# A change to a kernel

A Trainium2 kernel in raw Bass. Each change is traced through the code before it is run; then its result is given, and at the end why.

## The inputs

From the reference program:

~~~python
D_MODEL = 1024
BATCH = 1
SEQ = 256
DEPTH = 2
N_A_LAYERS = DEPTH // 2
N_B_LAYERS = DEPTH - N_A_LAYERS
FOX_HEADS = 16
FOX_HEAD_DIM = D_MODEL // FOX_HEADS
FOX_WIDTH = FOX_HEADS * FOX_HEAD_DIM
FOX_IN_COLS = 3 * FOX_WIDTH + FOX_HEADS
MLA_HEADS = 8
QK_NOPE_DIM = 128
QK_ROPE_DIM = 64
V_HEAD_DIM = 128
Q_LORA_RANK = 384
KV_LORA_RANK = 256
ROPE_BASE = 10000.0
D_FF = 4 * D_MODEL
Q_BLOCK = 128
EPS = 1e-6
N_MIXERS = 2
GLA_HEADS = 4
GLA_KEY_DIM = D_MODEL // 2
GLA_VAL_DIM = D_MODEL
GLA_HEAD_K = GLA_KEY_DIM // GLA_HEADS
GLA_HEAD_V = GLA_VAL_DIM // GLA_HEADS
GLA_GATE_RANK = 16
GLA_GATE_TAU = 16.0
GLA_CHUNK = 64
GLA_IN_DIM = 2 * GLA_KEY_DIM + 2 * GLA_VAL_DIM + GLA_GATE_RANK
SC_WIDTH = D_MODEL
CONV_WIDTH = 3
D_FF_2 = ((8 * D_MODEL // 3 + 255) // 256) * 256
N_GLA = (DEPTH + 1) // 2
N_SC = DEPTH // 2
RMS_EPS = 1e-6
_drawn_inputs = setup_inputs
def setup_inputs(seed=0):
    out = dict(first_inputs(seed))
    for name, value in second_inputs(seed + 1).items():
        if name != "x":
            out[name + "_2"] = value
    return out
def setup_inputs(seed=0):
    import zlib
    import numpy as np
    out = dict(_drawn_inputs(seed))
    spreads = {}
    factors = {'kv_norm_g': 7.687,
     'mla_kv_a_norm_g': 7.947,
     'mla_q_a_norm_g': 8.0,
     'norm_ffn_g_2': 4.701,
     'gla_head_norm_g_2': 8.0,
     'final_norm_g_2': 2.861}
    for name, (base, spread) in spreads.items():
        noise = np.random.default_rng([zlib.crc32(name.encode()), seed]).standard_normal(out[name].shape)
        drawn = base * np.exp(spread * noise) if base else spread * noise
        out[name] = __import__('jax').numpy.asarray(drawn.astype(out[name].dtype))
    for name, factor in factors.items():
        out[name] = (out[name] * factor).astype(out[name].dtype)
    return out
~~~

## The kernel

This version passes the check below. Parts that the changes do not touch are left out, as marked.

~~~python
from contextlib import ExitStack
import numpy as np
import concourse.bass as bass
from concourse import mybir
F32 = mybir.dt.float32
F32R = mybir.dt.float32r
U32 = mybir.dt.uint32
ALU = mybir.AluOpType
ACT = mybir.ActivationFunctionType
ds = bass.ds
P = 128
T = 256
TT = T // P
D = 1024
KD = D // P
EPS = 1e-6
FOX_H, FOX_DH = 16, 64
MLA_H, NOPE, ROPE, VDIM = 8, 128, 64, 128
# ... lines 19 to 22 left out
GLA_H, GLA_DK, GLA_DV, GLA_C = 4, 128, 256, 64
# ... lines 24 to 28 left out
CW = 256
CHUNK = KD * CW
W_HALF = CHUNK // 2 + 64
RAW_SLOTS = 4
W_SLOTS = 2
AHEAD = 3
FOX_LAG = 8
FOX_T = 14
# ... lines 37 to 42 stand in the diff
          ("CU0", 22), ("CD0", 16), ("SI", 12), ("SO", 4), ("CU1", 22), ("CD1", 16)]
C0 = {}
N_CHUNKS = 0
for _name, _n in STAGES:
    C0[_name] = N_CHUNKS
    N_CHUNKS += _n
VEC = {}
N_VEC = 0
for _name, _n in [("mix0", 8), ("ffn0", 8), ("kv", 8), ("mix1", 8), ("ffn1", 8), ("final1", 8), ("mix2", 8),
# ... lines 52 to 55 left out
VEC["x1"] = N_VEC
VEC["final1_sq"] = N_VEC + KD
CON = {}
# ... lines 59 to 64 left out
def shape_constants():
    con = np.zeros((P, N_CON), np.float32)
    at = lambda name, n: con[:, CON[name]:CON[name] + n]
    i = np.arange(P)
    at("ones", 128)[:] = 1.0
    at("ident", 128)[:] = np.eye(P)
    at("mask", 256)[:, 128:] = np.where(i[None, :] <= i[:, None], 0.0, MASKED)
    same = (i[:, None] // GLA_C) == (i[None, :] // GLA_C)
    upto = i[:, None] <= i[None, :]
    at("tri_chunk", 128)[:] = np.where(same & upto, 1.0 / GATE_TAU, 0.0)
    at("tile_mask", 128)[:] = np.where(upto, 1.0, 0.0)
    inv = (1.0 / (np.float32(10000.0) ** (np.arange(0, ROPE, 2, dtype=np.float32) / np.float32(ROPE)))).astype(np.float32)
    ang = np.arange(T, dtype=np.float32)[:, None] * inv[None, :]
    at("cos", 256)[:] = np.tile(np.cos(ang).T, (4, 1))
    at("sin", 256)[:] = np.tile(np.sin(ang).T, (4, 1)) * np.where(i % ROPE < ROPE // 2, -1.0, 1.0)[:, None]
    for h in range(FOX_H):
        at("pick", FOX_H)[[64 * (h % 2) + h, 64 * (h % 2) + 32 + h], h] = 1.0
    at("head_row", 3 * 32 + P)[:, 3 * 32] = 1.0
    return con
def build(nc, io):
    ctx = ExitStack()
    with ctx:
        used = [16512]
        def sb(name, shape, dt=F32, at=None):
            n = int(np.prod(shape[1:])) * 4
            if at is None:
                at = used[0]
                used[0] += (n + 31) // 32 * 32
            return nc.alloc_sbuf_tensor_at(name, shape, dt, offset=at)
        def split_tiles(name, n, past):
            start = used[0]
            used[0] += (past // 32 * 32 - start) % 256
            skip = past % 32 // 4
            return sb(name, [P, skip + n * 2 * T], F32R)[:, skip:].rearrange("p (n s t) -> p n s t", s=2, t=T)
        def bank(name):
            return ctx.enter_context(nc.psum_tensor(name, [P, 512], F32))
# ... lines 101 to 108 stand in the diff
        vec = sb("vec", [P, N_VEC + 2 * KD])
        con = sb("con", [P, N_CON])
        ssq = sb("ssq", [P, T])
        sqt = sb("sqt", [P, T])
        ssq_x1 = sb("ssq_x1", [P, T])
        sqt_x1 = sb("sqt_x1", [P, T])
        var = sb("var", [P, T + TT])
        var_x1 = sb("var_x1", [P, T + TT])
        std = sb("std", [P, T + TT])
        rstd = sb("rstd", [P, 3, T + TT])
        tmp = sb("tmp", [P, 4, T])
# ... lines 120 to 130 left out
        f_q = sb("f_q", [P, KD, T])
        f_k = sb("f_k", [P, KD, T])
# ... lines 133 to 176 left out
        g_aT = sb("g_aT", [GATE_ROWS, T])
# ... lines 178 to 221 left out
        w_lo_ready = sem("w_lo_ready")
        half_done = sem("half_done")
        act_evac = sem("act_evac")
        dve_evac = sem("dve_evac")
# ... lines 226 to 259 left out
        transposed = sem("transposed")
        probsT_ready = sem("probsT_ready")
        pv_done = sem("pv_done")
        gate_step = sem("gate_step")
        key_done = sem("key_done")
        cum_ready = sem("cum_ready")
        half_turned = [sem(f"half_turned{n}") for n in range(5)]
        rope_step = sem("rope_step")
        rope_cos = sem("rope_cos")
        rope_sin = sem("rope_sin")
        sel_ready = sem("sel_ready")
        gla_pe = sem("gla_pe")
        gla_act = sem("gla_act")
        gla_dve = sem("gla_dve")
        head_sq = sem("head_sq")
        head_gated = sem("head_gated")
        last_sq = sem("last_sq")
        out_gained = sem("out_gained")
        sc_ready = sem("sc_ready")
        dve_own = sem("dve_own")
        out_landed = sem("out_landed")
        STRAIGHT = (0, 0, 0)
        def halves_before(c, j, it=STRAIGHT):
            return 2 * c + j + 2 * it[1] * it[0]
        DE, AE = {}, {}
        n_d = n_a = 0
        for name, d, a in [("FG", 0, 1), ("FQA", 4, 0), ("FQB", 12, 0), ("FV", 0, 8), ("FO", 8, 0), ("U0", 0, 32), ("D0", 8, 0),
                           ("KVQ", 1, 0), ("KB", 8, 0), ("QR", 4, 0), ("QA", 4, 0), ("VB", 0, 4), ("QN", 4, 0), ("MO", 8, 0), ("U1", 0, 32),
                           ("D1", 8, 0), ("GA", 1, 0), ("GQK", 8, 0), ("GV", 0, 8), ("GG", 8, 0), ("GO", 8, 0),
# ... lines 289 to 291 left out
        AT = {}
        n_t = 0
        for name, n in [("x", 8), ("fctx", 8), ("FO", 8), ("U0", 32), ("D0", 16), ("lat", 5), ("mctx", 8), ("MO", 8),
                        ("U1", 32), ("x1", 8), ("gla", 8), ("GO", 8), ("CU0", 22), ("CD0", 8), ("sc", 8), ("SO", 8),
                        ("CU1", 22)]:
            AT[name] = n_t
# ... lines 298 to 303 left out
        RT = {"D0": 0, "D1": 8, "x1": 16}
# ... lines 305 to 307 left out
        for name, n in [("FG", 1), ("FQA", 4), ("FQB", 12), ("FV", 8), ("FPV", 8), ("FO", 8), ("U0", 32), ("D0", 2), ("KVQ", 6), ("KB", 8),
                        ("QR", 4), ("QA", 4), ("VB", 4), ("QN", 4), ("MPV", 8), ("MO", 8), ("U1", 32), ("D1", 2), ("GA", 1), ("GQK", 8),
# ... lines 310 to 313 left out
        def bank_of(stage, n):
            return gemm[(TURN[stage] + n) % 4]
# ... lines 316 to 325 left out
        def tmp_of(k):
            return (tmp, tmp2)[k // 4][:, k % 4, :]
# ... lines 328 to 330 left out
        NORMS = {}
        n_t = 0
        for n, (name, tiles, tok, feats) in enumerate(
                [("mix0", 0, True, D), ("ffn0", 8, False, D), ("mix1", 8, True, D), ("kv_a", 2, True, KVLORA),
                 ("q_a", 3, True, QLORA), ("ffn1", 8, False, D), ("final1", 8, True, D), ("mix2", 0, True, D),
# ... lines 336 to 339 left out
        def sums_before(name):
            n, _, tiles_before, _, _ = NORMS[name]
            return tiles_before + n - 1 - (n > NORMS["mix2"][0])
        def out_bank(t, e):
            return (score[t], (trans, gemm[(TURN["CD1"] + 2) % 4])[t])[e]
        def out_half(t, e):
            at = 4 * t + 2 * e
# ... lines 347 to 351 left out
        def rstd_of(name):
            return rstd[:, NORMS[name][0] % 3, :]
# ... lines 354 to 368 left out
        def first_half(h):
            at = h % 2 * (CHUNK // 2)
# ... lines 371 to 382 left out
        def split_half(t, c, j):
            kind, nk = kind_of(c)
            w = 1 if kind == "narrow" and j else HALF[kind]
            at = j * W_HALF + shift_of(c)
            return t[:, c % W_SLOTS, at:at + nk * w].rearrange("p (k n) -> p k n", k=nk)
# ... lines 388 to 392 left out
        def _(sp):
            def load(c, dst, src, it=STRAIGHT):
                if c >= RAW_SLOTS:
                    sp.wait_ge(w_lo_ready, halves_before(c - RAW_SLOTS + 1, 0, it))
# ... lines 397 to 468 left out
            sp.wait_ge(w_lo_ready, halves_before(c + 2 - RAW_SLOTS + 1, 0))
# ... lines 470 to 475 left out
            for stage, w, heads, cols in (("KB", wkvb, slice(0, 8), slice(0, NOPE)), ("QR", wqb, slice(0, 8), slice(NOPE, NOPE + ROPE)),
# ... lines 477 to 480 left out
                sp.wait_ge(w_lo_ready, halves_before(c - RAW_SLOTS + 1, 0))
# ... lines 482 to 505 left out
        def _(pool):
            zeroed = [0]
            def zero(name):
                n, tiles, before, _, _ = NORMS[name]
                pool.wait_ge(stat_done, n)
                nc.gpsimd.memset(ssq[:], 0.0).then_inc(pool_sum, 1)
            def add(name, m, tile, i=0, step=0):
                n, tiles, before, _, _ = NORMS[name]
# ... lines 514 to 517 left out
                nc.gpsimd.tensor_tensor(ssq[:], ssq[:], sqt[:], ALU.add).then_inc(pool_sum, 1)
            def latent(name, m, tile):
                pool.wait_ge(lat_squared, tile + 1)
                pool.wait_ge(pool_sum, sums_before(name) + 1 + m)
                nc.gpsimd.tensor_tensor(ssq[:], ssq[:], tmp_of(tile), ALU.add).then_inc(pool_sum, 1)
# ... lines 523 to 527 left out
            def gate(stage):
# ... lines 529 to 534 left out
                def low(t, i):
                    y = tmp[:, 2 + t % 2, :]
                    hi, lo = (hid[:, t, k, :] if isinstance(i, int) else hid[:, ds(4 * i + t, 1), k, :] for k in range(2))
                    pool.wait_ge(act_hi_ready, AT[stage] + t + 1 + 4 * i)
                    nc.gpsimd.tensor_tensor(lo, y, hi.bitcast(F32), ALU.subtract).then_inc(act_ready, 1)
# ... lines 540 to 550 left out
            with pool.Fori(0, 4) as i:
                for j in range(2):
                    pool.wait_ge(x_squared, 1 + j + 2 * i)
                    pool.wait_ge(pool_sum, sums + 1 + j + 2 * i)
                    nc.gpsimd.tensor_tensor(ssq[:], ssq[:], tmp2[:, 2 * j, :], ALU.add).then_inc(pool_sum, 1)
# ... lines 556 to 576 left out
            with pool.Fori(0, 4) as i:
                for j in range(2):
                    pool.wait_ge(x1_squared, 4 * i + 2 * j + 2)
                    pool.wait_ge(x1_sum, 1 + j + 2 * i)
                    nc.gpsimd.tensor_tensor(ssq_x1[:], ssq_x1[:], tmp2[:, 2 * j + 1, :], ALU.add).then_inc(x1_sum, 1)
                    pool.wait_ge(pool_sum, sums + 1 + j + 2 * i)
                    nc.gpsimd.tensor_tensor(ssq[:], ssq[:], tmp2[:, 2 * j, :], ALU.add).then_inc(pool_sum, 1)
            pool.wait_ge(dve_evac, DE["GQK"] + 1)
            nc.gpsimd.memset(g_sT[:], 0.0).then_inc(gla_zeroed, 1)
            for h in range(GLA_H):
                pool.wait_ge(gla_act, 15 + 4 * h)
                nc.gpsimd.tensor_tensor(tmp_of(2 * h), tmp_of(2 * h), tmp_of(2 * h + 1), ALU.add).then_inc(head_sq, 1)
            for m in range(KD - 1):
# ... lines 590 to 598 left out
        def _(pe):
# ... lines 600 to 606 left out
            def split_ready(c, j, it=STRAIGHT):
                pe.wait_ge(w_lo_ready, halves_before(c, j, it) + 1)
            def feature_block(ps, c, j, act, k0=0, col=0, start=True, stop=True, tiles=None, rows=P, ahead_of=None):
                wh, wl = split_half(w_hi, c, j), split_half(w_lo, c, j)
                nk, cols = kind_of(c)[1], slice(col, col + rows)
                last = None
                for k in range(nk):
                    if ahead_of is not None and ahead_of[0] == k:
                        ahead_of[1]()
                    if tiles is not None:
                        pe.wait_ge(act_ready, tiles[k] if isinstance(tiles, list) else tiles + k + 1)
                    nc.tensor.matmul(ps, wh[:, k, cols], act[:, k0 + k, 0, :], start=start and k == 0, stop=False)
                    nc.tensor.matmul(ps, wh[:, k, cols], act[:, k0 + k, 1, :], start=False, stop=False)
                    last = nc.tensor.matmul(ps, wl[:, k, cols], act[:, k0 + k, 0, :], start=False,
# ... lines 621 to 626 stand in the diff
                return nc.tensor.matmul(ps, wl, act[:, k, 0, :], start=False, stop=k == KD - 1)
            def two_blocks(blocks, act, arrived, early):
                for ps, c, j, rows, _ in blocks:
                    split_ready(c, j)
                    for k in range(early):
                        pe.wait_ge(act_ready, arrived(k))
                        tile_products(ps, c, j, act, k, rows)
                for k in range(early, KD):
                    pe.wait_ge(act_ready, arrived(k))
                    for ps, c, j, rows, halves in blocks:
                        last = tile_products(ps, c, j, act, k, rows)
                        if k == KD - 1:
                            last.then_inc(half_done, halves)
            def token_block(ps, wh, wl, t, act):
                tok = slice(t * P, (t + 1) * P)
# ... lines 642 to 647 left out
            def stat(name):
                n, tiles, _, tok, _ = NORMS[name]
                if name == "mix2":
                    pe.wait_ge(x1_sum, 1 + KD)
# ... lines 652 to 660 left out
                if name == "final2":
                    for t in range(TT):
                        cols, col = slice(t * P, (t + 1) * P), slice(T + t, T + t + 1)
                        nc.tensor.matmul(to[:, col], sums[:, cols], ones[:, 0:1], start=t == 0, stop=False)
                    pe.wait_ge(last_sq, 1)
                    for t in range(TT):
                        cols, col = slice(t * P, (t + 1) * P), slice(T + t, T + t + 1)
# ... lines 668 to 677 left out
            def plain(stage, act, tiles, evac, base, nch=4, first=0, early=0):
                if early:
                    two_blocks([(take_bank(stage, n, (evac, base + n + 1))[:, 0:T], C0[stage], n, P, 1) for n in range(2)],
                               act, lambda k: tiles + k + 1, early)
                for n in range(2 if early else first, 2 * nch):
# ... lines 683 to 685 left out
                    feature_block(ps[:, 0:T], c, j, act, tiles=tiles if n == 0 else None).then_inc(half_done, 1)
            def token_half(stage, n, act, evac, base):
                c, t = C0[stage] + n // 2, n % 2
                split_ready(c, 1)
                def both_halves(w):
                    at = shift_of(c)
                    v = w[:, c % W_SLOTS, :].rearrange("p (j m) -> p j m", j=2)[:, :, at:at + CHUNK // 2]
                    v = v.rearrange("p j (k n) -> p j k n", k=KD)
# ... lines 694 to 696 left out
                if t == 1:
                    last.then_inc(half_done, 2)
            def first_out(stage, ctx, n, tiles):
                ps = misc if n == 0 else gemm[(TURN[stage] + n) % 4]
                for k in tiles:
                    pe.wait_ge(act_ready, AT[ctx] + k + 1)
                    last = tile_products(ps[:, 0:T], C0[stage], n, act_b, k)
                if tiles[-1] == KD - 1:
                    last.then_inc(half_done, 1)
# ... lines 706 to 712 left out
            def up(stage, tiles, norm):
                b0 = TURN[stage]
                before = list(freed)
                with pe.Fori(0, 4) as i:
                    it = (i, 4, 8)
                    for n in range(8):
# ... lines 719 to 724 left out
                        feature_block(gemm[b][:, 0:T], c, j, act_a, tiles=tiles if n == 0 else None).then_inc(half_done, 1)
# ... lines 726 to 728 left out
            def down(stage, tiles):
                b0 = TURN[stage]
                before = list(freed)
                with pe.Fori(0, 4) as i:
                    it = (i, 4, 2)
                    for cc in range(4):
                        c = C0[stage] + cc
                        for j in range(2):
# ... lines 737 to 741 left out
                            feature_block(gemm[b][:, 0:T], c, j, hid, k0=8 * cc,
                                          start=cc == 0, stop=cc == 3,
                                          tiles=tiles + 8 * cc if j == 0 else None).then_inc(half_done, 1)
                for j in range(2):
                    freed[(b0 + j) % 4] = (dve_evac, DE[stage] + 6 + j + 1)
            def conv_up(stage, tiles, norm):
                b0 = TURN[stage]
                before = list(freed)
                def body(n, it, i):
# ... lines 751 to 757 left out
                    feature_block(gemm[b][:, 0:T], c, j, act_a, tiles=tiles if n == 0 else None).then_inc(half_done, 1)
# ... lines 759 to 767 left out
            def conv_down(stage, tiles):
                b0 = TURN[stage]
                before = list(freed)
                def body(cc, it, i):
                    c = C0[stage] + cc
                    k0 = sum(CD_K[:cc % 4])
                    for j in range(2):
# ... lines 775 to 779 left out
                        feature_block(gemm[b][:, 0:T], c, j, hid, k0=k0,
                                      start=cc % 4 == 0, stop=cc % 4 == 3,
                                      tiles=tiles + k0 if j == 0 else None).then_inc(half_done, 1)
# ... lines 783 to 798 left out
            def fox_gates():
# ... lines 800 to 802 left out
                feature_block(ps[0:FOX_H, 0:T], c, 0, act_a, tiles=AT["x"], rows=FOX_H).then_inc(half_done, 2)
# ... lines 804 to 850 left out
            for s in range(26):
                if s < 16:
# ... lines 853 to 860 left out
                    feature_block(ps[:, 0:T], c, j, act_a, ahead_of=between).then_inc(half_done, 1)
# ... lines 862 to 883 left out
            opening = [take_bank("KVQ", n, lat_done(n))[:, 0:T] for n in range(2)]
            for n, tiles in ((0, range(7)), (1, range(4)), (0, (7,)), (1, range(4, 8))):
                split_ready(c, n)
                for k in tiles:
                    pe.wait_ge(act_ready, AT["D0"] + 2 * k + 1)
                    last = tile_products(opening[n], c, n, act_b, k)
                if tiles[-1] == KD - 1:
                    last.then_inc(half_done, 1)
                    if n == 0:
                        stat("mix1")
            for n, act in ((2, act_a), (3, act_a), (4, act_b), (5, act_a)):
# ... lines 895 to 897 left out
                feature_block(ps[:, 0:T], c + n // 2, n % 2, act, tiles=tiles).then_inc(half_done, 1)
                if n == 3:
                    stat("kv_a")
            pe.wait_ge(act_ready, AT["lat"] + 2)
            for j in range(2):
                split_ready(C0["KB"], j)
                for n in range(4 * j, 4 * j + 4):
                    ps = take_bank("KB", n, (dve_evac, DE["KB"] + n + 1))
                    last = feature_block(ps[:, 0:T], C0["KB"], j, m_act, col=(n % 4) * P)
                    last.then_inc(*((key_done, 1) if n % 4 < 3 else (half_done, 1)))
                    if n == 3:
                        stat("q_a")
            pe.wait_ge(act_ready, AT["lat"] + 5)
            def q_half(stage, j):
# ... lines 912 to 916 left out
                last.then_inc(half_done, 1)
            def v_half(j):
                split_ready(C0["VB"], j)
                wh, wl = split_half(w_hi, C0["VB"], j), split_half(w_lo, C0["VB"], j)
# ... lines 921 to 923 left out
                last.then_inc(half_done, 1)
            def mla_scores(h):
# ... lines 926 to 928 left out
                blocks = ((0, slice(0, 128), 128), (1, slice(128, 384), 256))
                for q, cols, keys in blocks:
# ... lines 931 to 933 left out
                for q, cols, keys in blocks:
                    for e in range(2):
                        r = slice(64 * e, 64 * e + 64)
# ... lines 937 to 940 left out
            def mla_pv(h):
                cols = slice(VDIM * h, VDIM * h + VDIM)
# ... lines 943 to 945 left out
                ps = take_bank("MPV", h, (act_ready, AT["mctx"] + h + 1))
# ... lines 947 to 961 left out
                if 8 <= s < 11:
                    if s == 8:
                        split_ready(C0["MO"], 0)
                    first_out("MO", "mctx", 0, ((0, 1), (2, 3), (4,))[s - 8])
            second_out("MO", "mctx", 5)
            plain("MO", act_b, AT["mctx"], dve_evac, DE["MO"], first=2)
            up("U1", AT["MO"], "ffn1")
            down("D1", AT["U1"])
# ... lines 970 to 976 stand in the diff
            pe_step = [0]
            def step(last):
                pe_step[0] += 1
                last.then_inc(gla_pe, 1)
            def gla_gates():
                pe.wait_ge(dve_evac, DE["GA"] + 1)
                pe.wait_ge(gla_small_landed, 32)
                for t in range(TT):
                    r = slice(32 * t, 32 * t + GATE_RANK)
                    step(nc.tensor.matmul(score[t][:, 0:512], g_aT[r, t * P:(t + 1) * P], g_up[r, :], start=True, stop=True))
# ... lines 987 to 994 left out
            for n in range(1, 8):
                c, j = C0["GQK"] + n // 2, n % 2
                split_ready(c, j)
                ps = take_bank("GQK", n, (dve_evac, DE["GQK"] + n + 1))
                feature_block(ps[:, 0:T], c, j, act_a).then_inc(half_done, 1)
                if n == 2:
                    gla_gates()
            def gla_scores(t):
                pe.wait_ge(gla_dve, 11)
                for h in range(GLA_H):
                    for c in range(2):
                        at = c * GLA_C
                        first = K_B + t * P if c else K_A + t * GLA_C
                        last = nc.tensor.matmul(score[t][:, h * P + at:h * P + at + GLA_C], g_kk[:, h, first:first + P],
                                                g_qi[:, h, t * P + at:t * P + at + GLA_C], start=True, stop=True)
# ... lines 1010 to 1015 left out
            def gla_out(n):
                h = n // 2
                e = slice(n * P, (n + 1) * P)
# ... lines 1019 to 1048 left out
            for n in range(8):
# ... lines 1050 to 1052 left out
                feature_block(ps[:, 0:T], c, j, act_a).then_inc(half_done, 1)
# ... lines 1054 to 1063 left out
            for n in range(24):
# ... lines 1065 to 1069 left out
                feature_block(ps[:, 0:T], c, j, act_a, tiles=AT["CD0"] if n == 0 else None).then_inc(half_done, 1)
# ... lines 1071 to 1086 left out
        def _(act):
            act.dma_start(vec[:, 0:N_VEC], io["vec"]).then_inc(vec_landed, 16)
            def prep(c, j, it=STRAIGHT, first=False, more=0):
# ... lines 1090 to 1098 left out
                if 2 * nc_ + nj >= 2 * W_SLOTS:
                    act.wait_ge(half_done, h - 2 * W_SLOTS + 1)
                nc.scalar.copy(split_half(w_hi, nc_, nj), raw_half(nc_, nj)).then_inc(w_hi_ready, 1)
# ... lines 1102 to 1112 left out
            def root(name):
                act.wait_ge(var_ready, NORMS[name][0] + 1)
                cols = stat_cols(name)
                nc.scalar.activation(std[:, cols], (var_x1 if name == "mix2" else var)[:, cols], ACT.Sqrt).then_inc(std_ready, 1)
# ... lines 1117 to 1127 left out
            def up(stage):
                nc.scalar.preload_act_table(ACT.Sqrt)
                with act.Fori(0, 4) as i:
# ... lines 1131 to 1133 left out
                    for n in range(8):
# ... lines 1135 to 1138 left out
                        act.wait_ge(half_done, halves_before(c, j, (i, 4, 8)) + 1)
                        nc.scalar.activation(tmp[:, n % 4, :], bank_of(stage, n)[:, 0:T], ACT.Relu).then_inc(act_evac, 1)
# ... lines 1141 to 1158 left out
            def conv_up(stage, down, conv, norm):
                def step(n, it, i):
# ... lines 1161 to 1173 left out
                    if n % 4 >= 2 and n >= 4:
                        act.wait_ge(act_ready, AT[stage] + 2 * (n // 4) + n % 2 - 1 + 4 * i)
                    nc.scalar.activation(tmp[:, n % 4, :], tmp2[:, 2 + n % 2, :], ACT.Copy, scale=w).then_inc(tap_ready, 1)
                def silu(n, i):
                    if n % 4 < 2:
                        act.wait_ge(conv_done, CONV[stage] + n + 1 + 8 * i)
                        nc.scalar.activation(tmp2[:, n % 2, :], tmp[:, n % 4, :], ACT.Silu).then_inc(silu_ready, 1)
# ... lines 1181 to 1232 left out
            nc.scalar.copy(split_half(w_hi, C0["FG"], 0), raw_half(C0["FG"], 0)).then_inc(w_hi_ready, 2)
# ... lines 1234 to 1239 left out
            for i in range(2):
                ks = slice(4 * i, 4 * i + 4)
                act.wait_ge(first_landed[i], 16)
                nc.scalar.copy(split_half(w_hi, c, 0)[:, ks, :], raw_half(c, 0)[:, ks, :]).then_inc((first_hi_ready, w_hi_ready)[i], 1)
# ... lines 1244 to 1247 left out
            act.wait_ge(half_done, 1)
            nc.scalar.copy(f_z[:], bank_of("FG", 0)[0:FOX_H, 0:T]).then_inc(act_evac, 1)
# ... lines 1250 to 1253 left out
            for s in range(27):
# ... lines 1255 to 1270 left out
                if 17 <= s < 24 and s % 2:
                    g = (s - 17) // 2
                    act.wait_ge(half_done, 2 * (C0["FV"] + g) + 2)
                    for t in range(TT):
                        nc.scalar.activation(f_v[:, t, g * CW:(g + 1) * CW], bank_of("FV", 2 * g + t)[:, 0:CW], ACT.Copy,
                                             scale=rstd_of("mix0")[:, T + t:T + t + 1]).then_inc(act_evac, 1)
# ... lines 1277 to 1285 left out
            for n in range(6):
# ... lines 1287 to 1289 left out
                else:
                    m = n if n < 4 else n - 1
                    ps = bank_of("KVQ", n)[:, 0:T]
                    act.wait_ge(half_done, 2 * C0["KVQ"] + n + 1)
# ... lines 1294 to 1312 left out
            for s in range(MLA_H + 5):
# ... lines 1314 to 1318 left out
                if s in (2, 3):
                    j = s - 2
                    act.wait_ge(half_done, 2 * C0["VB"] + j + 1)
                    act.wait_ge(rstd_ready, ROOTS.index("kv_a") + 1)
                    for t in range(TT):
                        nc.scalar.activation(m_v[:, t, 512 * j:512 * j + 512], bank_of("VB", 2 * j + t)[:], ACT.Copy,
                                             scale=rstd_of("kv_a")[:, T + t:T + t + 1]).then_inc(act_evac, 1)
# ... lines 1326 to 1361 left out
            for n in range(8):
                c = C0["GV"] + n // 2
                if n == 0:
                    act.wait_ge(rstd_ready, ROOTS.index("mix2") + 1)
                if n % 2:
                    act.wait_ge(half_done, 2 * c + 2)
                    for t in range(TT):
                        nc.scalar.activation(g_v[:, t, (n // 2) * CW:(n // 2 + 1) * CW], bank_of("GV", n - 1 + t)[:, 0:CW], ACT.Copy,
                                             scale=rstd_of("mix2")[:, T + t:T + t + 1]).then_inc(act_evac, 1)
# ... lines 1371 to 1424 left out
            for n in range(24):
# ... lines 1426 to 1432 left out
                if part == 0:
                    act.wait_ge(half_done, 2 * c + j + 1)
                    if g:
                        act.wait_ge(dve_evac, DE["SI"] + 4 * (g - 1) + j + 1)
                    nc.scalar.copy(s_c[:, j, :], bank_of("SI", n)[:, 0:T]).then_inc(act_evac, 1)
# ... lines 1438 to 1454 left out
            for e in range(2):
                act.wait_ge(turned, 4 * e + 4)
                nc.scalar.activation(out_half(1, e), out_bank(1, e)[:], ACT.Copy,
                                     scale=rstd_of("final2")[:, T + 1:T + 2]).then_inc(out_scaled[1], 1)
        @block.vector
        def _(dve):
            def prep(c, j, it=STRAIGHT, first=False):
# ... lines 1462 to 1465 left out
                dve.wait_ge(w_hi_ready, halves_before(nc_, nj, it) + 1)
                nc.vector.tensor_tensor(split_half(w_lo, nc_, nj), raw_half(nc_, nj), split_half(w_hi, nc_, nj).bitcast(F32),
                                        ALU.subtract).then_inc(w_lo_ready, 1)
            def low_tile(n, dst, src, hi, scale=None, extra=None):
                dve.wait_ge(act_hi_ready, n + 1)
                if scale is None:
                    nc.vector.tensor_tensor(dst, src, hi.bitcast(F32), ALU.subtract).then_inc(act_ready, 1)
# ... lines 1473 to 1475 left out
            def variance(name):
                n, _, _, tok, feats = NORMS[name]
                cols = stat_cols(name)
                dve.wait_ge(stat_done, n + 1)
                if n and name in ROOTS:
                    dve.wait_ge(std_ready, ROOTS.index("mix2" if name == "final1" else name))
                if name in ("kv_a", "q_a"):
                    dve.wait_ge(eps_ready, 1)
                    nc.vector.scalar_tensor_tensor(out=var[:, cols], in0=misc[:, cols], scalar=1.0 / feats, in1=eps_in[:, cols],
                                                   op0=ALU.mult, op1=ALU.add).then_inc(var_ready, 1)
                    return
                nc.vector.tensor_scalar(var[:, cols], misc[:, cols], 1.0 / feats, EPS, ALU.mult,
                                        ALU.add).then_inc(var_ready, 1)
            def inverse_rms(name):
# ... lines 1490 to 1492 left out
                nc.vector.reciprocal(rstd_of(name)[:, cols], std[:, cols]).then_inc(rstd_ready, 1)
# ... lines 1494 to 1502 left out
            def link(last):
                own_n[0] += 1
                last.then_inc(dve_own, 1)
                dve.wait_ge(dve_own, own_n[0])
            def residual(stage, name, at, first=None):
                for n in range(8):
                    c, j = C0[stage] + n // 2, n % 2
                    dve.wait_ge(half_done, 2 * c + j + 1)
                    ps = bank_of(stage, n) if n or first is None else first
                    nc.vector.tensor_tensor(x[:, n, :], ps[:, 0:T], x[:, n, :], ALU.add).then_inc(dve_evac, 1)
# ... lines 1513 to 1517 left out
            def up(stage):
                with dve.Fori(0, 4) as i:
                    def low(n):
# ... lines 1521 to 1530 left out
            def down(stage, norm_name, names, at):
                inverse_square(norm_name)
                with dve.Fori(0, 4) as i:
                    it = (i, 4, 2)
                    def low(j, m):
# ... lines 1536 to 1539 left out
                    for cc in range(4):
                        for j in range(2):
                            c = C0[stage] + cc
                            prep(c, j, it)
                            if cc == 3:
                                if j == 1:
                                    low(0, 0)
                                dve.wait_ge(half_done, halves_before(c, j, it) + 1)
# ... lines 1548 to 1553 left out
                                nc.vector.tensor_tensor(x[:, t, :], x[:, t, :], tmp[:, j, :], ALU.add).then_inc(resid_ready, 1)
                    for m in range(len(names)):
                        low(1, m)
            def conv_up(stage, conv, norm_name):
                def step(n, it, i):
# ... lines 1559 to 1562 left out
                    dve.wait_ge(half_done, halves_before(c, j, it) + 1)
# ... lines 1564 to 1570 left out
                def taps(n, i):
# ... lines 1572 to 1576 left out
                    nc.vector.scalar_tensor_tensor(out=y[:, 1:T], in0=u[:, 0:T - 1], scalar=w1, in1=y[:, 1:T],
                                                   op0=ALU.mult, op1=ALU.add).then_inc(tap_mid, 1)
                    dve.wait_ge(tap_mid, CV[stage] + n + 1 + 8 * i)
                    nc.vector.scalar_tensor_tensor(out=y[:, 2:T], in0=u[:, 0:T - 2], scalar=w0, in1=y[:, 2:T],
                                                   op0=ALU.mult, op1=ALU.add).then_inc(conv_done, 1)
# ... lines 1582 to 1587 left out
            def conv_down(stage, name, at):
                def low(j, it, i):
# ... lines 1590 to 1596 left out
                def body(cc, it, i):
                    c = C0[stage] + cc
                    last = cc % 4 == 3
                    for j in range(2):
# ... lines 1601 to 1603 left out
                        if last:
                            if late:
                                low(0, it, i)
                            dve.wait_ge(half_done, halves_before(c, j, it) + 1)
                            xt = x[:, ds(2 * i + j, 1), :] if it[1] else x[:, 6 + j, :]
                            ps = bank_of(stage, j)[:, 0:T]
                            nc.vector.tensor_tensor(xt, ps, xt, ALU.add).then_inc(dve_evac, 1)
# ... lines 1611 to 1618 left out
            def scaled(stage, n, half, dst, norm_name, rows=P):
                dve.wait_ge(half_done, half)
                nc.vector.tensor_tensor(dst, bank_of(stage, n)[0:rows, 0:T], rstd_of(norm_name)[0:rows, 0:T],
                                        ALU.mult).then_inc(dve_evac, 1)
            def copied(stage, n, half, dst):
                dve.wait_ge(half_done, half)
                nc.vector.tensor_copy(dst, bank_of(stage, n)[:, 0:T]).then_inc(dve_evac, 1)
# ... lines 1626 to 1649 left out
            nc.vector.tensor_tensor(split_half(w_lo, c, 0), raw_half(c, 0), split_half(w_hi, c, 0).bitcast(F32),
                                    ALU.subtract).then_inc(w_lo_ready, 2)
# ... lines 1652 to 1657 left out
            for i in range(2):
                ks = slice(4 * i, 4 * i + 4)
                dve.wait_ge((first_hi_ready, w_hi_ready)[i], (1, 3)[i])
                nc.vector.tensor_tensor(split_half(w_lo, c, 0)[:, ks, :], raw_half(c, 0)[:, ks, :],
                                        split_half(w_hi, c, 0)[:, ks, :].bitcast(F32),
                                        ALU.subtract).then_inc((first_lo_ready, w_lo_ready)[i], 1)
            prep(c, 1, first=True)
            first = vec[:, VEC["final1"]:VEC["final1"] + KD]
            nc.vector.tensor_tensor(vec[:, VEC["x1"]:VEC["x1"] + KD], first, vec[:, VEC["mix2"]:VEC["mix2"] + KD],
                                    ALU.mult).then_inc(gains_ready, 1)
            nc.vector.tensor_tensor(vec[:, VEC["final1_sq"]:VEC["final1_sq"] + KD], first, first, ALU.mult).then_inc(gains_ready, 1)
            for s in range(27):
                if s == 0:
                    dve.wait_ge(sq_x, 4)
                    nc.vector.tensor_tensor(tmp[:, 0:2, :], tmp[:, 0:2, :], tmp[:, 2:4, :], ALU.add).then_inc(dve_own, 1)
                    prep(C0["FQA"] + 1, 0, first=True)
                    dve.wait_ge(sq_x, KD)
# ... lines 1675 to 1677 left out
                    nc.vector.tensor_tensor(ssq[:], tmp[:, 0, :], tmp[:, 1, :], ALU.add).then_inc(first_sum, 1)
# ... lines 1679 to 1685 left out
                if s == 4:
# ... lines 1687 to 1689 left out
                    nc.vector.tensor_scalar(f_z[:], f_z[:], f_bias[:], None, ALU.add).then_inc(gate_step, 2)
# ... lines 1691 to 1733 left out
            def key_scaled(n):
                if n % 4 < 3:
                    dve.wait_ge(key_done, 3 * (n // 4) + n % 4 + 1)
                scaled("KB", n, 2 * C0["KB"] + (n // 4 if n % 4 < 3 else n // 4 + 1), m_k[:, n, :], "kv_a")
            for n in range(6):
# ... lines 1739 to 1744 left out
                if n == 4:
                    variance("kv_a")
                    scaled("KVQ", n, 2 * c + j + 1, m_kr_raw[:], "mix1")
                    inverse_rms("kv_a")
                else:
                    m = n if n < 4 else n - 1
                    low_tile(AT["lat"] + m, m_act[:, m, 1, :], bank_of("KVQ", n)[:, 0:T], m_act[:, m, 0, :],
# ... lines 1752 to 1762 left out
            for i, scale in enumerate((MLA_SCALE, -MLA_SCALE)):
                nc.vector.tensor_scalar(q_scale[:, i, :], rstd_of("q_a")[:, T:T + TT], scale, None, ALU.mult).then_inc(q_scaled, 1)
            dve.wait_ge(q_scaled, 2)
            prep(C0["KB"], 1)
            def rope(n):
# ... lines 1768 to 1770 left out
                nc.vector.tensor_tensor(dst, tmp_of(n), m_lat[:, n, :], ALU.add).then_inc(rope_step, 1)
# ... lines 1772 to 1775 left out
            for s in range(MLA_H + 5):
# ... lines 1777 to 1788 left out
                    norm_probs(s - 2, FOX_H, m_prob, m_sum, m_inv, 3)
                if s % 2 and s < MLA_H:
                    maxima(s - 1, FOX_H, m_logit, m_max, m_nmax, None)
                    maxima(s, FOX_H, m_logit, m_max, m_nmax, None)
                if s >= 5:
                    low_tile(AT["mctx"] + s - 5, act_b[:, s - 5, 1, :], bank_of("MPV", s - 5)[:, 0:T], act_b[:, s - 5, 0, :])
                if s < 6 and s != 3:
                    prep(C0["QA"] + s // 2, s % 2)
            residual("MO", "ffn1", "MO", misc)
            dve.wait_ge(gains_ready, 2)
            up("U1")
            down("D1", "ffn1", [("x1", act_a)], "x1")
            for j in range(2):
                prep(C0["GA"], j)
            prep(C0["GQK"], 0)
            variance("final1")
            dve.wait_ge(var_ready, NORMS["final1"][0] + 1)
            link(nc.vector.tensor_scalar(var_x1[:], var[:], EPS, None, ALU.mult))
            dve.wait_ge(stat_done, NORMS["mix2"][0] + 1)
# ... lines 1808 to 1814 stand in the diff
                last.then_inc(gla_dve, 1)
                if wait:
                    dve.wait_ge(gla_dve, dve_step[0])
            def bcum(g):
                return score[g][:].rearrange("p (c s) -> p c s", s=GLA_C)
            for n in range(8):
                c, j = C0["GQK"] + n // 2, n % 2
                if n:
                    prep(c, j)
                scaled("GQK", n, 2 * c + j + 1, (g_q, g_k)[n // 4][:, n % 4, :], "mix2")
                if n == 3:
                    for t in range(TT):
                        dve.wait_ge(gla_pe, 1 + t)
                        dve.wait_ge(gla_small_landed, 32)
                        link(nc.vector.tensor_tensor(g_z[:, t, :], score[t][:], g_bias[:], ALU.add))
# ... lines 1830 to 1841 left out
            for n in range(8):
                prep(C0["GV"] + n // 2, n % 2)
                if n == 0:
                    for g in range(2):
                        dve.wait_ge(gla_act, 5 + 3 * g)
                        hs = slice(2 * g, 2 * g + 2)
                        cum = bcum(g)
                        link(nc.vector.tensor_copy(g_last[:, 8 * g:8 * g + 8], cum[:, :, GLA_C - 1:GLA_C].squeeze(2)))
                        ends = g_last[:, 8 * g:8 * g + 8].rearrange("p (h c) -> p h c", h=2)
                        cum = cum.rearrange("p (h c) s -> p h c s", h=2)
                        link(nc.vector.tensor_tensor(g_end[:, hs, 0:1], ends[:, :, 0:1], ends[:, :, 1:2], ALU.add))
                        nc.vector.tensor_tensor(far_keys()[:, hs], ends[:, :, 0:3:2].unsqueeze(3).broadcast_to([P, 2, 2, GLA_C]),
                                                cum[:, :, 0:3:2, :], ALU.subtract)
                        link(nc.vector.tensor_copy(g_end[:, hs, 1:2], ends[:, :, 1:2]))
# ... lines 1856 to 1858 left out
                if n == 1:
                    dve.wait_ge(dve_evac, DE["GQK"] + 8)
# ... lines 1861 to 1918 left out
            dve.wait_ge(silu_ready, SL["GG"] + KD)
# ... lines 1920 to 1923 left out
            dve.wait_ge(resid_ready, RT["x1"] + KD)
# ... lines 1925 to 1927 left out
            for n in range(24):
# ... lines 1929 to 1937 left out
                if part == 1:
                    dve.wait_ge(act_evac, AE["SI"] + m + 1)
                    dve.wait_ge(half_done, 2 * c + j + 1)
# ... lines 1941 to 1946 left out
                    nc.vector.scalar_tensor_tensor(out=y[:, 1:T], in0=v[:, 0:T - 1], scalar=gain("sc_conv", 3 * m + 1),
                                                   in1=y[:, 1:T], op0=ALU.mult, op1=ALU.add).then_inc(tap_mid, 1)
# ... lines 1949 to 1952 left out
                if part == 2:
                    dve.wait_ge(half_done, 2 * c + j + 1)
                    if g:
                        dve.wait_ge(act_ready, AT["sc"] + m - 2 + 1)
                    nc.vector.tensor_tensor(tmp[:, 2 + j, :], ps, tmp[:, j, :], ALU.mult).then_inc(dve_evac, 1)
# ... lines 1958 to 1973 left out
def kernel(**inputs):
# ... lines 1975 to 1986 left out
    rows = lambda v: np.ascontiguousarray(v.reshape(KD, P, -1).transpose(1, 0, 2).reshape(P, -1))
# ... lines 1988 to 2002 left out
~~~

## The check

Each version is built for the chip and then run in the instruction-level simulator with its race detector on. The run must end, and the outputs must be finite and agree with the reference within bounds. A version can fail by a data race, a semaphore race, a deadlock, NaN or inf, wrong values, a read of memory that it has not written, or a refusal by the build. The simulator fills memory that was never written with NaN and refuses most reads of bytes that still belong to an earlier tile. The race detector takes semaphore waits and drains, with what follows from them, as order. Queue order serves between TensorE's matmuls and transposes, except in the row-tile case below; on another engine it does not order a compute instruction's write after an earlier compute instruction's read, whatever the distance. It also counts as data races, when nothing orders them, two engines on one PSUM bank and 32-partition quadrant, reads included; two matmuls from different row tiles of one tiling mode into one bank and quadrant; and two Pool instructions in which different Q7 cores both read or both write the same 16 partitions, the cores being counted from each operand's start partition. A wait on an engine's compute instruction covers its earlier compute instructions. Most reads of SBUF or PSUM bytes last written under another tensor's name are refused, padding included.

## Change 1, to the kernel above

~~~diff
--- before.py
+++ after.py
@@ -37,6 +37,7 @@
 CD_K = (6, 6, 5, 5)
 K_A, K_X, K_B = 0, 128, 256
 GATE_ROWS = 32 + GATE_RANK
+GATE_LOW = 64
 OUT_RUNS = ((0, 0), (1, 0), (0, 1), (1, 1))
 STAGES = [("FG", 1), ("FQA", 2), ("FQB", 6), ("FV", 4), ("FO", 4), ("U0", 16), ("D0", 16), ("KVQ", 3), ("KB", 1), ("QR", 1),
           ("QA", 1), ("VB", 1), ("QN", 1), ("MO", 4), ("U1", 16), ("D1", 16), ("GA", 1), ("GQK", 4), ("GV", 4), ("GG", 4), ("GO", 4),
@@ -101,8 +102,8 @@
         def sem(name):
             return ctx.enter_context(nc.semaphore(name))
         w_raw = sb("w_raw", [P, RAW_SLOTS, CHUNK])
-        w_hi = sb("w_hi", [P, W_SLOTS, 2 * W_HALF], F32R)
-        w_lo = sb("w_lo", [P, W_SLOTS, 2 * W_HALF], F32R)
+        w_parts = sb("w_parts", [P, 2, W_SLOTS, 2 * W_HALF], F32R)
+        w_hi, w_lo = w_parts[:, 0], w_parts[:, 1]
         x = sb("x", [P, KD, T])
         act_a = split_tiles("act_a", KD, past=240)
         act_b = split_tiles("act_b", KD, past=240)
@@ -621,6 +622,11 @@
                                             stop=stop and k == nk - 1)
                 return last
             def tile_products(ps, c, j, act, k, rows=P):
+                if c == C0["GA"]:
+                    at = j * W_HALF + k * P
+                    both = w_parts[:, :, c % W_SLOTS, at:at + GATE_LOW]
+                    nc.tensor.matmul(ps, both, act[:, k, 0, :], start=k == 0, stop=False)
+                    return nc.tensor.matmul(ps, both, act[:, k, 1, :], start=False, stop=k == KD - 1)
                 wh, wl = split_half(w_hi, c, j)[:, k, 0:rows], split_half(w_lo, c, j)[:, k, 0:rows]
                 nc.tensor.matmul(ps, wh, act[:, k, 0, :], start=k == 0, stop=False)
                 nc.tensor.matmul(ps, wh, act[:, k, 1, :], start=False, stop=False)
@@ -970,7 +976,7 @@
             split_ready(C0["GA"], 1)
             ps = take_bank("GA", 0, (dve_evac, DE["GA"] + 1))
             first_key = take_bank("GQK", 0, (dve_evac, DE["GQK"] + 1))
-            two_blocks([(ps[0:GATE_ROWS, 0:T], C0["GA"], 0, GATE_ROWS, 2), (first_key[:, 0:T], C0["GQK"], 0, P, 1)], act_a,
+            two_blocks([(ps[:, 0:T], C0["GA"], 0, P, 2), (first_key[:, 0:T], C0["GQK"], 0, P, 1)], act_a,
                        lambda k: AT["x1"] + k + 1, 6)
             stat("final1")
             stat("mix2")
@@ -1808,7 +1814,11 @@
             nc.vector.scalar_tensor_tensor(out=var_x1[:], in0=trans[:, 0:T + TT], scalar=1.0 / D, in1=var_x1[:], op0=ALU.mult,
                                            op1=ALU.add).then_inc(var_ready, 1)
             inverse_rms("mix2")
-            scaled("GA", 0, 2 * C0["GA"] + 2, g_aT[:], "mix2", rows=GATE_ROWS)
+            dve.wait_ge(half_done, 2 * C0["GA"] + 2)
+            low = slice(GATE_LOW, GATE_LOW + GATE_ROWS)
+            nc.vector.tensor_tensor(g_aT[:], bank_of("GA", 0)[0:GATE_ROWS, 0:T], rstd_of("mix2")[0:GATE_ROWS, 0:T], ALU.mult)
+            link(nc.vector.tensor_tensor(tmp[0:GATE_ROWS, 0, :], bank_of("GA", 0)[low, 0:T], rstd_of("mix2")[low, 0:T], ALU.mult))
+            nc.vector.tensor_tensor(g_aT[:], g_aT[:], tmp[0:GATE_ROWS, 0, :], ALU.add).then_inc(dve_evac, 1)
             dve_step = [0]
             def step(last, wait=False):
                 dve_step[0] += 1
~~~

### Trace

1. The hunks in order.
 - A constant `GATE_LOW = 64` is added.
 - `w_hi` and `w_lo` become two views of one tensor, `w_parts [P, 2, W_SLOTS, 2*W_HALF]`.
 - `tile_products` gains a branch for chunk `C0["GA"]`. It makes two matmuls per k with a `[P, 2, 64]` stationary operand, in place of three.
 - The GA block now writes `ps[:, 0:T]`, 128 partitions instead of 48.
 - The vector engine replaces one `scaled` call by three `tensor_tensor` ops over `g_aT`, `tmp[0:48, 0, :]`, the GA bank and `rstd_of("mix2")`. They touch `dve_own` and `dve_evac`.

2. Space and addresses. `CHUNK` is 8 * 256 = 2048 and `W_HALF` is 1024 + 64 = 1088, so one slot is 2176 words. Each old tensor took 2 * 2176 * 4 = 17408 bytes, a multiple of 32. The joined tensor takes 34816 bytes, so `x` and all later tensors keep their offsets. In `w_parts` the part step is 4352 words, the slot step 2176. `w_parts[:, 0]` covers the old `w_hi` bytes, `w_parts[:, 1]` the old `w_lo` bytes. Uses such as `t[:, c % W_SLOTS, at:...]` index three dims as before, and every printed use goes through such slices.

3. Which bytes does the new operand read? The stage sums give 93 for `C0["GA"]`, so the slot is 1. For k = 0, 3 and 7 with j = 0, `at` is 0, 384 and 896, reading columns at..at+63 of each part. `split_half` gives `j * W_HALF + shift_of(c)` plus `k * w`. The two agree if GA's `w` is 128 and its shift is 0. Both `HALF` and `shift_of` stand in left-out lines.

4. What do the printed lines say about that shift? `w_parts` starts at 16512 + 32768 = 49280, which is 128 mod 256. The activations, which are moving operands, are placed 240 past a multiple of 256. A shift that depends on the chunk fits the token stages, where the weights are the moving operand. In GA they are stationary. This supports a shift of 0 but does not prove it. A width of 128 fits the `[:, k, 0:rows]` slice, which took 48 of a wider block. Nothing printed contradicts the new indexing; some doubt remains.

5. Were columns 48 to 63 written? With a width of 128 the hi copy and the lo subtraction cover whole half-blocks, under the name `w_parts`. Those columns feed only PSUM rows 48..63 and 112..127, and the vector engine reads only rows 0..47 and 64..111. Stale weights there reach no output.

6. Readiness of the lo part. The first matmul now reads lo as well as hi. `split_ready` waits for `w_lo_ready`, and that increment comes from the subtraction that itself waited for `w_hi_ready`. Both halves of GA are waited for before `two_blocks` runs its early tiles. The slot is released only by `half_done` after k = 7, with its increment of 2 unchanged. No open access here.

7. The operand as an instruction: 128 partitions from dim 0, then a step of 4352 with count 2 and a step of 1 with count 64. The step fits 16 bits, and the later dims step inside the partition as the Trainium skill's SBUF page requires. The stationary side has 128 columns, the output 128 partitions by 256 fp32 = 1 KiB in one bank. One risk is whether the builder flattens a two-dim stationary operand; the Trainium skill describes `step_elem`/`num_elem` pairs for any operand, so it is encodable.

8. The accumulation group. k = 0 starts with `start=True` on the hi activation and k = 7 stops on the low activation. Each k adds W*a_hi and W*a_lo over both halves. Rows 0..47 hold hi * (a_hi + a_lo), rows 64..111 lo * (a_hi + a_lo). Their sum is the old three products plus the tiny lo*lo term. The start flag clears bits over all four quadrants of GA's bank; is another group open there? `take_bank` gives GA and the first key separate turns, and the bank wait on the earlier evacuation covers all its partitions. The group is alone.

9. The three vector ops. The first writes `g_aT` rows 0..47. The second reads PSUM and `rstd` from partition 64 and writes `tmp` from partition 0. Its two inputs share start partition 64, 48 partitions from there end at 111, and only one input is in PSUM. The reciprocal writes `rstd` over every partition. The third adds two SBUF inputs that both start at 0. These are legal fp32 operands.

10. Does the third op read bytes not yet landed? The first carries no increment. The second is wrapped in `link`, which increments `dve_own` and waits for the new count; a wait on an engine's compute instruction covers its earlier compute instructions, so both `g_aT` and `tmp` have landed. The read of `rstd` after `inverse_rms` stands where `scaled` read it, and the added rows come from the same reciprocal. Any wait between is in left-out lines, and the row change does not alter the need for it.

11. Is `tmp` slot 0 free? Its last printed use is in D1, `x += tmp[:, j, :]`, on this same engine. Queue order does not protect the new write from that read. The read increments `resid_ready`. The x1 squares need the residual, Pool sums them into `x1_sum`, PE waits `1 + KD` before `stat("mix2")`, and the vector engine waits for that `stat_done`. The chain orders the write after the read. The squares that Pool sums during D1 are in `tmp2`.

12. Later users of slot 0. Pool adds head squares there only after `gla_act` 15, and their producers depend on the GLA gates. `gla_gates` waits `dve_evac` GA + 1, which the third op increments after reading `tmp`. The later writers therefore come after it.

13. Evacuation. `dve_evac` rises by exactly one, as with `scaled`, so the DE table still holds. The third op comes after both PSUM reads, and the link wait covers them, so PE cannot reuse GA's bank early. The extra `dve_own` tick is counted in `own_n`, so later links still wait for the right value.

14. Weighing. No ordering fault or numeric loss was found. The riskiest new access is the direct `w_parts` operand, whose readiness `split_ready` closes; its stride and missing shift rest partly on unseen definitions. The `tmp` reuse is closed by the `x1_sum` and `stat_done` chain. A pass is the forecast, with wrong values or a build refusal as the remaining risk.

Verdict before the run: it passes the check (chance of passing: 77 in 100).

### Result

The version was refused by the build.

~~~text
AssertionError: matmul: the stationary operand (lhsT) lowers to [[8704, 128], [4352, 2], [1, 64]], which must be a [K, M] pattern with exactly one free dimension (got 3 dims including the partition dim); slice or rearrange lhsT so its free dims merge (the compiler back end: "RHS AP can only have one free dimension")
  line 599, in build: @block.tensor
  line 979, in _: two_blocks([(ps[:, 0:T], C0["GA"], 0, P, 2), (first_key[:, 0:T], C0["GQK"], 0, P, 1)], act_a,
  line 639, in two_blocks: tile_products(ps, c, j, act, k, rows)
  line 628, in tile_products: nc.tensor.matmul(ps, both, act[:, k, 0, :], start=k == 0, stop=False)
~~~

## Trying a fix

The build refuses the stationary operand `both`, lowered to [[8704, 128], [4352, 2], [1, 64]]. Here 8704 is the row of `w_parts` (2 parts * 2 slots * 2176 words), 4352 the step between parts and 64 the columns of each. A step of 4352 cannot merge with a run of 64, so two free dimensions remain where `matmul` takes one. The slice `w_parts[:, :, c % W_SLOTS, at:at + GATE_LOW]` sets it off; step 7 saw this risk and let it pass. A repair that keeps two matmuls per k can put hi and lo columns into one run before the matmuls. Half 1 of GA's slot is prepared but read by no matmul, so its `w_hi` side can hold eight runs of 112 columns: hi at 0, lo at 64. Its packing must finish before PE reads it, and before the preparation of the slot's next chunk can block the vector engine.

~~~diff
--- before.py
+++ after.py
@@ -105,4 +105,6 @@
         w_parts = sb("w_parts", [P, 2, W_SLOTS, 2 * W_HALF], F32R)
         w_hi, w_lo = w_parts[:, 0], w_parts[:, 1]
+        gate_at, gate_span = W_HALF + 64, GATE_LOW + GATE_ROWS
+        gate_w = w_hi[:, C0["GA"] % W_SLOTS, gate_at:gate_at + KD * gate_span].rearrange("p (k n) -> p k n", k=KD)
         x = sb("x", [P, KD, T])
         act_a = split_tiles("act_a", KD, past=240)
@@ -270,4 +272,5 @@
         rope_sin = sem("rope_sin")
         sel_ready = sem("sel_ready")
+        gate_packed = sem("gate_packed")
         gla_pe = sem("gla_pe")
         gla_act = sem("gla_act")
@@ -624,6 +627,5 @@
             def tile_products(ps, c, j, act, k, rows=P):
                 if c == C0["GA"]:
-                    at = j * W_HALF + k * P
-                    both = w_parts[:, :, c % W_SLOTS, at:at + GATE_LOW]
+                    both = gate_w[:, k, :]
                     nc.tensor.matmul(ps, both, act[:, k, 0, :], start=k == 0, stop=False)
                     return nc.tensor.matmul(ps, both, act[:, k, 1, :], start=False, stop=k == KD - 1)
@@ -977,5 +979,6 @@
             ps = take_bank("GA", 0, (dve_evac, DE["GA"] + 1))
             first_key = take_bank("GQK", 0, (dve_evac, DE["GQK"] + 1))
-            two_blocks([(ps[:, 0:T], C0["GA"], 0, P, 2), (first_key[:, 0:T], C0["GQK"], 0, P, 1)], act_a,
+            pe.wait_ge(gate_packed, 2)
+            two_blocks([(ps[0:gate_span, 0:T], C0["GA"], 0, gate_span, 2), (first_key[:, 0:T], C0["GQK"], 0, P, 1)], act_a,
                        lambda k: AT["x1"] + k + 1, 6)
             stat("final1")
@@ -1805,4 +1808,8 @@
             up("U1")
             down("D1", "ffn1", [("x1", act_a)], "x1")
+            dve.wait_ge(w_lo_ready, halves_before(C0["GA"], 1) + 1)
+            for part, first_col in ((w_hi, 0), (w_lo, GATE_LOW)):
+                nc.vector.tensor_copy(gate_w[:, :, first_col:first_col + GATE_ROWS],
+                                      split_half(part, C0["GA"], 0)[:, :, 0:GATE_ROWS].bitcast(F32)).then_inc(gate_packed, 1)
             for j in range(2):
                 prep(C0["GA"], j)
~~~

Each stationary operand is now one run of 112 words, and `gate_packed` orders both copies before PE. The runs take words 1152 to 2047 of a 2176-word slot, so no space is added; columns 48 to 63 hold finite older weights and feed unread rows. The main risk is a deadlock: the wait after D1 needs `prep` to run three halves ahead, as `AHEAD` and the `first=True` calls suggest, on left-out lines. The unbuilt vector ops are a smaller risk. Chance of passing: 76 in 100.

The patched version passed the check.

The run confirms the cure for the check, not on a chip: GA keeps two matmuls per k. The forecast's "three halves ahead" is too strong: for the wait, two suffice, since D1's last call is two halves before GA's half 1. That lookahead was guessed from left-out lines. The patch adds two copies, and PE holds both blocks' early tiles for them. The joined `w_parts` stays, though the operand no longer needs it.

## Why change 1 failed

Without `perf_mode=DoubleRow`, a matmul's stationary operand must be a [K, M] pattern whose free dims merge into exactly one. The rule comes from the build's message; the general access-pattern encoding does not grant the second dim. Before the change, `wh` and `wl` each took one column range of one k, so every stationary operand of `tile_products` was a single run, and the distance between the two tensors never entered an operand.

On a chip. The build refuses this version, so no program exists and nothing reaches a chip.

The trace in hindsight. Step 7 went wrong. It wrote out the right pattern, asked whether the builder flattens a two-dim stationary operand, and closed the question with "so it is encodable". The SBUF page's `step_elem`/`num_elem` pairs describe operands in general and give no leave for two free dims on the stationary side of a matmul.

The printed code offered a warning. The passing kernel's weight operands, `wh[:, k, cols]` and `split_half(w_hi, c, j)[:, k, 0:rows]`, and `g_kk[:, h, first:first + P]` each leave one free dim. `both` was the first printed stationary operand with two.

Step 14 kept a build refusal as a remaining risk, yet tied the doubt to unseen definitions of stride and shift. The part step was already derived in step 2 from printed numbers, and it was enough to show that the dims cannot merge. The patched version bears out steps 8 to 13 as far as the check reaches: the sum of the two row groups and the reuse of `tmp` passed.

To carry over. When a change builds a matmul's stationary operand from a new view, lower it to steps and counts and confirm that its free dims merge into one, meaning that the outer step equals the inner step times the inner count. The general access-pattern encoding does not settle this.
